# A change to a kernel

A Trainium2 kernel in Tile. Each change is traced through the code before it is run; then its result is given, and at the end why.

## The inputs

From the reference program:

~~~python
D_MODEL = 1024
BATCH = 1
SEQ = 1024
DEPTH = 1
RWKV_WIDTH = D_MODEL // 2
RWKV_HEAD = 64
RWKV_HEADS = RWKV_WIDTH // RWKV_HEAD
DECAY_RANK = 64
AAA_RANK = 64
GATE_RANK = 128
RWKV_SPLITS = (RWKV_WIDTH, 2 * RWKV_WIDTH, 3 * RWKV_WIDTH,
               3 * RWKV_WIDTH + DECAY_RANK, 3 * RWKV_WIDTH + DECAY_RANK + AAA_RANK)
N_RWKV_COLS = 3 * RWKV_WIDTH + DECAY_RANK + AAA_RANK + GATE_RANK
LNX_EPS = 64e-5
S5_WIDTH = D_MODEL // 2
S5_GROUP = 16
S5_GROUPS = S5_WIDTH // S5_GROUP
S5_STATE = 64
STEP_MIN = 1e-3
STEP_MAX = 1e-1
N_IN_COLS = N_RWKV_COLS + S5_WIDTH + 2 * D_MODEL
D_FF = 256 * ((8 * D_MODEL // 3 + 255) // 256)
CONV_WIDTH = 3
NORM_EPS = 1e-6
kernel_name = 'hybrid_rwkv7_s5_gated_merge_convffn'
~~~

The reference program's inputs, by name, type and shape:

~~~text
x: float32 [1, 1024, 1024]
norm_mix_pre: float32 [1, 1024]
norm_mix_post: float32 [1, 1024]
norm_ffn_pre: float32 [1, 1024]
norm_ffn_post: float32 [1, 1024]
w_in: float32 [1, 1024, 4352]
b_gate: float32 [1, 2048]
rwkv_shift_mu: float32 [1, 1792]
rwkv_w0: float32 [1, 512]
rwkv_w2: float32 [1, 64, 512]
rwkv_a0: float32 [1, 512]
rwkv_a2: float32 [1, 64, 512]
rwkv_g2: float32 [1, 128, 512]
rwkv_k_k: float32 [1, 512]
rwkv_k_a: float32 [1, 512]
rwkv_r_k: float32 [1, 8, 64]
rwkv_lnx_w: float32 [1, 512]
rwkv_lnx_b: float32 [1, 512]
s5_a_re: float32 [1, 32, 64]
s5_a_im: float32 [1, 32, 64]
s5_b_re: float32 [1, 32, 64, 16]
s5_b_im: float32 [1, 32, 64, 16]
s5_c_re: float32 [1, 32, 16, 64]
s5_c_im: float32 [1, 32, 16, 64]
s5_d: float32 [1, 512]
s5_log_step: float32 [1, 32]
s5_w_glu: float32 [1, 512, 512]
s5_b_glu: float32 [1, 512]
w_branch_rwkv: float32 [1, 512, 1024]
w_branch_s5: float32 [1, 512, 1024]
w_out: float32 [1, 1024, 1024]
ffn_w_up: float32 [1, 1024, 5632]
ffn_conv_w: float32 [1, 3, 5632]
ffn_conv_b: float32 [1, 5632]
ffn_w_down: float32 [1, 2816, 1024]
~~~

## The kernel

This version passes the check below. Parts that the changes do not touch are left out, as marked.

~~~python
import math
from contextlib import ExitStack
import numpy as np
import concourse.bass as bass
import concourse.tile as tile
from concourse import mybir
F32 = mybir.dt.float32
F32R = mybir.dt.float32r
I32 = mybir.dt.int32
AF = mybir.ActivationFunctionType
ALU = mybir.AluOpType
AX = mybir.AxisListType
PSUM = bass.MemoryType.PSUM
DRAM = bass.MemoryType.DRAM
D = 1024
T = 1024
NK = D // 128
NH = 8
HD = 64
FT = 22
# ... lines 21 to 26 stand in the diff
for _n, _c in (("g_mix_pre", 8), ("g_mix_post", 8), ("g_ffn_pre", 8), ("g_ffn_post", 8),
               ("b_gate", 16), ("mu", 14), ("w0", 4), ("a0", 4), ("k_k", 4), ("k_a", 4),
               ("r_k", 4), ("lnx_w", 4), ("lnx_b", 4), ("b_glu", 4),
               ("cw0", 44), ("cw1", 44), ("cw2", 44), ("cb", 44)):
    VEC[_n] = (_o, _c)
    _o += _c
# ... lines 33 to 39 stand in the diff
NCST = _o
def _constants():
    c = np.zeros((128, NCST), np.float32)
    def put(name, a):
        o, n = CST[name]
        c[:, o:o + n] = a
# ... lines 46 to 52 stand in the diff
    for lane in range(128):
        for i in range(8):
            x[lane, i, 4 * i + lane // 32] = 1
    put("xinit", x.reshape(128, 256))
    put("smask", np.broadcast_to((np.arange(512) % 64 != 0)[None, :], (128, 512)))
    return c
class Kern:
    def __init__(self, tc, a, out, dbg=None):
        self.tc, self.nc, self.a, self.out = tc, tc.nc, a, out
        self.dbg = dbg or {}
        self.n = 0
        tc.cur_priority += 1000000
    def dump(self, name, ap):
        if name in self.dbg:
            self.nc.sync.dma_start(self.dbg[name], ap)
    def nm(self, s):
        self.n += 1
        return f"{s}_{self.n}"
    def t4(self, shape):
        return self.s5p.tile(list(shape), F32, tag="T4", name=self.nm("t4"), bufs=NT4)
    def t2(self, dt=F32, shape=(128, 512)):
        return self.work.tile(list(shape), dt, tag="T2", name=self.nm("t2"))
    def ev(self, shape=(128, 512)):
        return self.evp.tile(list(shape), F32, tag="ev", name=self.nm("ev"))
    def mmp(self):
        return self.ps.tile([128, 1024], F32, tag="mm", name=self.nm("mm"), bufs=2)
    def gmp(self):
        if self.tail:
            self.flip = not self.flip
            return self.mmp()[:, 0:512] if self.flip else self.chp()
        return self.ps.tile([128, 512], F32, tag="gm", name=self.nm("gm"), bufs=self.ngm)
    def rp(self, shape=(128, 512)):
        return self.ps.tile(list(shape), F32, tag="rp", name=self.nm("rp"), bufs=2)
    def chp(self, par=None):
        tag = "ch" if par is None else f"ch{par}"
        return self.ps.tile([128, 512], F32, tag=tag, name=self.nm("ch"), bufs=2)
    def chk(self, bufs=2):
        return self.psx.tile([128, 1024], F32, tag="chk", name=self.nm("chk"), bufs=bufs)
    def chb(self):
        return self.psx.tile([128, 512], F32, tag="chb", name=self.nm("chb"), bufs=2)
    def vec(self, name, i):
        o, _ = VEC[name]
        return self.vecs[:, o + i:o + i + 1]
    def cst(self, name):
        o, n = CST[name]
        return self.csts[:, o:o + n]
    def rsqrt(self, x, n, tag):
        nc = self.nc
        V = nc.vector
        y = self.small.tile([128, n], F32, tag=tag + "y", name=self.nm("rsy"), bufs=2)
        h = self.small.tile([128, n], F32, tag=tag + "h", name=self.nm("rsh"), bufs=2)
        yi = y.bitcast(I32)
        V.tensor_scalar(yi, x.bitcast(I32), 1, None, ALU.logical_shift_right)
        V.tensor_scalar(yi, yi, -1.0, float(0x5F3759DF), ALU.mult, ALU.add)
        for _ in range(3):
            V.tensor_tensor(h, y, y, ALU.mult)
            V.scalar_tensor_tensor(h, h, -0.5, x, ALU.mult, ALU.mult)
            V.scalar_tensor_tensor(y, h, 1.5, y, ALU.add, ALU.mult)
        return y
    def load_w(self, *srcs):
        nc = self.nc
        wh, wl = [], []
        with self.tc.high_priority(HPW):
            for src in srcs:
                for o in range(0, src.shape[1], 512):
                    n = min(512, src.shape[1] - o)
                    h = self.wp.tile([128, 512], F32R, tag="wh", name=self.nm("wh"), bufs=NWH)
                    l = self.wp.tile([128, 512], F32R, tag="wl", name=self.nm("wl"), bufs=NWL)
                    f = self.wp.tile([128, 512], F32, tag="wf", name=self.nm("wf"), bufs=NWF)
                    nc.sync.dma_start(f[:, :n], src[:, o:o + n])
                    nc.scalar.copy(h[:, :n], f[:, :n])
                    nc.vector.tensor_tensor(l[:, :n], f[:, :n], h[:, :n].bitcast(F32), ALU.subtract)
                    wh.append(h)
                    wl.append(l)
        return wh, wl
    def mm3_steps(self, ps, w, wk, xh, xl):
        wh, wl = w
        n = len(xh)
        for k in range(n):
            j = wk + k
            self.open += (k == 0) - (k == n - 1)
            o = slice(j % 4 * 128, j % 4 * 128 + 128)
            a, b = wh[j // 4][:, o], wl[j // 4][:, o]
            mm = self.nc.tensor.matmul
            mm(ps, a, xh[k], start=k == 0, stop=False)
            mm(ps, a, xl[k], start=False, stop=False)
            mm(ps, b, xh[k], start=False, stop=k == n - 1)
            yield 0.68
    def mm3(self, *args):
        for _ in self.mm3_steps(*args):
# ... lines 143 to 178 left out
    def split(self, hi, lo, x, eng=None):
        self.nc.scalar.copy(hi, x)
# ... lines 181 to 189 left out
    def sumsq(self, ss, sq, first):
        for tb in range(4):
            self.nc.tensor.matmul(ss[:, tb:tb + 1], sq[:, tb * 128:(tb + 1) * 128], self.ones1,
                                  start=first and tb == 0, stop=True, skip_group_check=True)
# ... lines 194 to 203 left out
    def rstd(self, ss, eps, scale):
        v = self.small.tile([128, 4], F32, tag="rv", name=self.nm("rv"), bufs=2)
        self.nc.vector.tensor_scalar(v, ss[:, :4], scale, eps, ALU.mult, ALU.add)
        return self.rsqrt(v, 4, "nr")
    def spread(self, bc, y):
        for tb in range(4):
            self.nc.tensor.matmul(bc[:, tb * 128:(tb + 1) * 128], y[:, tb:tb + 1].to_broadcast([128, 128]),
                                  self.cst("ident"), start=tb == 0, stop=True, skip_group_check=True)
    def setup(self):
# ... lines 213 to 215 left out
        nc.gpsimd.dma_start(self.csts[:, 0:128], self.a["cst"][:, 0:128])
        nc.gpsimd.dma_start(self.vecs, self.a["vec"])
        nc.gpsimd.dma_start(self.csts[:, 128:NCST], self.a["cst"][:, 128:NCST])
# ... lines 219 to 238 left out
    def s5_setup(self):
        nc, V = self.nc, self.nc.vector
# ... lines 241 to 243 left out
        with self.tc.tile_pool(reuse_waits="tile", name="s5tmp", bufs=1) as pool:
# ... lines 245 to 268 left out
            def exp_parts(x):
# ... lines 270 to 279 left out
                for kk in (k1, k2):
                    i = sm(dt=I32)
                    V.tensor_scalar(i, kk, 127.0, 2.0 ** 23, ALU.add, ALU.mult)
# ... lines 283 to 297 left out
            C2 = float(np.round((TWO_PI - C1) * 2 ** 20) / 2 ** 20)
# ... lines 299 to 350 left out
            def halves(top, bot, name):
                y = c.tile([128, 32], F32, name=name)
                for (x, sg), sl in ((top, slice(0, 64)), (bot, slice(64, 128))):
                    V.tensor_scalar(y[sl], x[sl], float(sg), None, ALU.mult)
# ... lines 355 to 363 left out
            ar = c.tile([128, 9, 32], F32, name="s5ar")
            ai = c.tile([128, 9, 32], F32, name="s5ai")
            nc.gpsimd.memset(ar[:, 0, :], 1.0)
            nc.gpsimd.memset(ai[:, 0, :], 0.0)
            V.tensor_tensor(ar[:, 1, :], r, co, ALU.mult)
            V.tensor_tensor(ai[:, 1, :], r, si, ALU.mult)
            for w in (1, 2, 4):
                br = ar[:, w:w + 1, :].to_broadcast([128, w, 32])
                bi = ai[:, w:w + 1, :].to_broadcast([128, w, 32])
                xr_, xi_ = ar[:, 1:w + 1, :], ai[:, 1:w + 1, :]
# ... lines 374 to 377 left out
                V.tensor_tensor(ar[:, w + 1:2 * w + 1, :], t1, t2, ALU.subtract)
# ... lines 379 to 383 left out
            s["ar"], s["ai"] = ar, ai
            q1 = c.tile([128, 9, 32], F32, name="s5q1")
            q2 = c.tile([128, 9, 32], F32, name="s5q2")
            V.tensor_copy(q1[0:64], ar[0:64])
            V.tensor_scalar(q1[64:128], ai[64:128], -1.0, None, ALU.mult)
            V.tensor_scalar(q2[0:64], ai[0:64], -1.0, None, ALU.mult)
            V.tensor_scalar(q2[64:128], ar[64:128], -1.0, None, ALU.mult)
# ... lines 391 to 393 left out
    def s5_load(self, b):
        g8 = slice(b * 8, b * 8 + 8)
# ... lines 396 to 400 left out
    def s5_tables(self, b, d):
        nc, V, G, A = self.nc, self.nc.vector, self.nc.gpsimd, self.nc.scalar
        s, a = self.s5, self.a
        g8 = slice(b * 8, b * 8 + 8)
        mm = nc.tensor.matmul
        def bc_c(x):
            return x[:, g8].unsqueeze(2).to_broadcast([128, 8, 16])
        bre, bim, cre, cim = self.s5w[b]
        def small():
            return self.s5p.tile([128, 8, 16], F32, tag="sml", bufs=6, name=self.nm("sml"))
        def lin(out, x, p, y, q, op, eng):
            t1, t2 = small(), small()
# ... lines 413 to 415 left out
        bb, bw, bx = small(), small(), small()
# ... lines 417 to 421 left out
        for t, x, p in ((w, bw, s["ar"]), (wt, bx, s["ai"])):
            V.tensor_tensor(t.rearrange("p g j c -> p j g c"), x.unsqueeze(1).to_broadcast([128, 8, 8, 16]),
                            p[:, 0:8, g8].unsqueeze(3).to_broadcast([128, 8, 8, 16]), ALU.mult)
# ... lines 425 to 427 left out
        cb = self.s5p.tile([128, 8, 9, 16], F32, tag="cb", name=self.nm("cb"), bufs=2)
        def tab(eng, t, x, q, j0):
            eng.tensor_tensor(t[:, :, j0:9, :].rearrange("p g j c -> p j g c"), x.unsqueeze(1).to_broadcast([128, 9 - j0, 8, 16]),
                              q[:, j0:9, g8].unsqueeze(3).to_broadcast([128, 9 - j0, 8, 16]), ALU.mult)
# ... lines 432 to 435 left out
        tab(V, cb, cre, s["q2"], 1)
        tab(V, ct2, cim, s["q1"], 1)
        V.tensor_tensor(cb[:, :, 1:9, :], cb[:, :, 1:9, :], ct2[:, :, 1:9, :], ALU.subtract)
        yield 0, T_TAB if b else T_TAB0
        wT = self.s5p.tile([128, 8, 3, 64], F32, tag="wT", name=self.nm("wT"))
        ps = self.chk().rearrange("p (g n) -> p g n", n=128)
        for g in range(8):
            nc.tensor.transpose(ps[:, g], w[:, g], self.cst("ident"))
        A.copy(wT[:, :, 0:2, :], ps.rearrange("p g (a n) -> p g a n", n=64))
# ... lines 445 to 447 left out
        G.memset(kpad[:, :, 0:7, :], 0.0)
        ps = self.chk().rearrange("p (g n) -> p g n", n=128)
        for g in range(8):
            mm(ps[0:16, g], bb[:, g, :], ca[:, g, 0:8, :], start=g % 4 == 0, stop=True, skip_group_check=True)
        A.copy(kpad[:, :, 7:15, :], ps[0:16].rearrange("p g (j c) -> p g j c", c=16))
        dg = self.s5p.tile([16, 8, 16], F32, tag="dg", name=self.nm("dg"))
        o, _ = CST["ident"]
        V.tensor_tensor(dg, self.csts[0:16, o:o + 16].unsqueeze(1).to_broadcast([16, 8, 16]),
                        s["d"][:, g8].unsqueeze(2).to_broadcast([16, 8, 16]), ALU.mult)
        V.tensor_tensor(kpad[:, :, 7, :], kpad[:, :, 7, :], dg, ALU.add)
        toep = self.t4(shape=(128, 8, 8, 16))
        for i in range(8):
            nc.sync.dma_start(toep[16 * i:16 * i + 16], kpad[:, :, i:i + 8, :])
        cs, sn, ph = self.t4(shape=(128, 8, 128)), self.t4(shape=(128, 8, 128)), self.t4(shape=(128, 8, 128))
        nrow = self.cst("nrow").unsqueeze(1).to_broadcast([128, 8, 128])
        def bc_n(x):
            return x[:, g8].unsqueeze(2).to_broadcast([128, 8, 128])
        V.tensor_tensor(ph, nrow, bc_n(s["fh"]), ALU.mult)
        V.tensor_scalar(cs, ph, MAGIC, -MAGIC, ALU.add, ALU.add)
        V.tensor_tensor(ph, ph, cs, ALU.subtract)
        V.tensor_tensor(sn, nrow, bc_n(s["fl"]), ALU.mult)
        V.tensor_tensor(ph, ph, sn, ALU.add)
        V.tensor_scalar(cs, ph, MAGIC, -MAGIC, ALU.add, ALU.add)
        V.tensor_tensor(ph, ph, cs, ALU.subtract)
        A.activation(cs, ph, AF.Abs)
        A.activation(sn, ph, AF.Sin, scale=SIN_SCALE)
        A.activation(cs, cs, AF.Sin, bias=self.hpi, scale=-SIN_SCALE)
        d.update(ca=ca, cb=cb, cs=cs, sn=sn, toep=toep, wT=wT)
        yield 1.8, T_TRIG
    def s5_batch(self, b, d, ys):
        nc, V, G, A = self.nc, self.nc.vector, self.nc.gpsimd, self.nc.scalar
        s = self.s5
        mm = nc.tensor.matmul
        ca, cb, cs, sn, toep, wT = (d[n] for n in ("ca", "cb", "cs", "sn", "toep", "wT"))
        u8 = self.u8[b]
        z = self.t4(shape=(128, 8, 128))
        G.memset(z[:, :, 0:1], 0.0)
        rot = self.t4(shape=(128, 8, 128))
        yield 0, T_US
        p1, p2 = (self.chk().rearrange("p (g n) -> p g n", n=128) for _ in range(2))
        for p, o in ((p1, 0), (p2, 1)):
            for g in range(8):
                mm(p[:, g], wT[:, g, o:o + 2, :], u8[:, g, :], start=g % 4 == 0, stop=True, skip_group_check=True)
        r2 = self.t4(shape=(128, 8, 128))
        V.tensor_tensor(rot, p1, cs, ALU.mult)
        V.tensor_tensor(r2, p2, sn, ALU.mult)
        V.tensor_tensor(rot, rot, r2, ALU.add)
        for g in range(8):
            gg = b * 8 + g
            V.tensor_tensor_scan(z[:, g, 1:128], s["rho"][:, gg:gg + 1].to_broadcast([128, 127]),
                                 rot[:, g, 0:127], 0.0, ALU.mult, ALU.add)
        V.tensor_tensor(rot, z, sn, ALU.mult)
        V.tensor_tensor(z, z, cs, ALU.mult)
        y8 = self.t4(shape=(128, 8, 128))
        yield 3.6, T_SCAN
        ps = self.chk().rearrange("p (g n) -> p g n", n=128)
        for g in range(8):
            mm(ps[:, g], toep[:, g], u8[:, g, :], start=g % 4 == 0, stop=False, skip_group_check=True)
            mm(ps[:, g], ca[:, g, 1:9, :], z[:, g, :], start=False, stop=False, skip_group_check=True)
            mm(ps[:, g], cb[:, g, 1:9, :], rot[:, g, :], start=False, stop=True, skip_group_check=True)
        A.copy(y8, ps)
        nc.sync.dma_start(ys.rearrange("j c g n -> (j c) g n"), y8)
        yield 5.4, 0
    def rwkv_setup(self):
        nc = self.nc
        self.S = [self.rk.tile([128, 2, 64], F32, name=f"S{g}") for g in range(2)]
        for g in range(2):
            nc.gpsimd.memset(self.S[g], 0.0)
    def tg(self, tag, bufs, shape=(128, 512), dt=F32, pool=None):
        return (pool or self.rk).tile(list(shape), dt, tag=tag, name=self.nm(tag), bufs=bufs)
    def rwkv_tiles(self, d, g, th):
        d.update(g=g, th=th)
        pool = self.rk if g else self.rka
        d["ar"] = self.tg("ar", 1, (128, 2, 8, 128), pool=pool)
        d["bk"] = self.tg("bk", 1, (128, 2, 8, 128), pool=self.rka)
        d["gr"] = self.tg("gr", 1, (128, 2, 8, 2, 128), pool=pool)
        d["v"] = {}
        d["pt"] = self.tg("pt", 2, (128, 8, 2))
        d["md"] = self.dram.tile([2, 2, 16, 32, 32], F32, tag="md", name=self.nm("md"), bufs=3)
        d["bv"] = self.dram.tile([2, 128, 512], F32, tag="bv", name=self.nm("bv"), bufs=3)
    def rwkv_front(self, d, u):
        nc, V, G, A = self.nc, self.nc.vector, self.nc.gpsimd, self.nc.scalar
        mm = nc.tensor.matmul
# ... lines 531 to 537 stand in the diff
            return x.rearrange("p (c t) -> p c t", t=64)
        def ld(src):
            t = self.tg("ld", NLD)
            nc.sync.dma_start(t, src[:, o])
            return t
        k, tz, ta = (ld(x) for x in (self.RKV[4 + p], self.TZ[p], self.TA[p]))
        A.activation(kk, k, AF.Square, scale=self.vec("k_k", p))
        yield 0, T_LD
        st = self.rp((128, 4, 2))
        for tb in range(4):
            mm(st[:, tb], kk[:, tb * 128:(tb + 1) * 128], self.cst("ones_bd")[:, 0:128:64], start=tb == 0, stop=True,
               skip_group_check=True)
        sv = self.small.tile([128, 8], F32, tag="sv", name=self.nm("sv"), bufs=2)
        V.tensor_scalar(sv, st.rearrange("p a b -> p (a b)"), 1e-24, None, ALU.max)
        y = self.rsqrt(sv, 8, "pr")
        G.tensor_scalar(tz, tz, 1.0, 1.0, ALU.add, ALU.mult)
        V.tensor_tensor_scan(tz, self.cst("smask"), tz, 0.0, ALU.mult, ALU.add)
        G.memset(pe[:, :, 0:1], 1.0)
        A.activation(pe[:, :, 1:65], c64(tz), AF.Exp, scale=-0.5 * CDEC)
        A.activation(tz, tz, AF.Exp, scale=0.5 * CDEC)
        G.tensor_copy(d["pt"][:, :, u], pe[:, :, 64])
        r = ld(self.RKV[p])
        yield 0.9, T_KN, 1.5
        kb = self.rp()
        A.copy(c64(yb), y.unsqueeze(2).to_broadcast([128, 8, 64]))
# ... lines 563 to 590 stand in the diff
        V.tensor_tensor(r, pb, v, ALU.mult)
        nc.gpsimd.dma_start(d["bv"][u], r)
        d["v"][u] = v
        yield 0.55, 1.5
    def rwkv_nat(self, d):
        nc, A = self.nc, self.nc.scalar
        mm = nc.tensor.matmul
        ident = self.cst("ident")
# ... lines 599 to 605 stand in the diff
                ps = self.rp((128, 4, 128))
                for c in range(4):
                    nc.tensor.transpose(ps[:, c], d["bk"][:, u, 4 * q + c], ident)
                A.copy(d["bkn"][:, u, 4 * q:4 * q + 4], ps)
                yield 0.5, 0
                ps = self.rp((128, 4, 128))
                for c in range(4):
# ... lines 613 to 621 stand in the diff
        mt = self.tg("mt", 1, (128, 2, 1024), pool=self.rka)
        x = self.tg("x", 1, (128, 2, 8, 32), pool=self.rka)
        for rr in range(4):
            nc.gpsimd.dma_start(mt[32 * rr:32 * rr + 32], d["md"].rearrange("u b c q t -> (b c) u (q t)"))
        A.copy(x, self.cst("xinit").rearrange("p (s t) -> p s t", t=32).unsqueeze(1).to_broadcast([128, 2, 8, 32]))
        mt = mt.rearrange("p u (q t) -> p u q t", t=32)
        for q in range(31):
            ns, m = q // 4 + 1, 31 - q
            tm = self.tg("tm", 1, (128, 256), pool=self.rka)
            tv = tm[:, :2 * ns * m].rearrange("p (u s t) -> p u s t", t=m, u=2)
            V.tensor_tensor(tv, x[:, :, 0:ns, q:q + 1].to_broadcast([128, 2, ns, m]),
                            mt[:, :, q:q + 1, q + 1:32].to_broadcast([128, 2, ns, m]), ALU.mult)
            V.tensor_tensor(x[:, :, 0:ns, q + 1:32], x[:, :, 0:ns, q + 1:32], tv, ALU.add)
        xds = self.dram.tile([32, 2, 8, 4, 32], F32, tag="xd", name=self.nm("xd"), bufs=2)
        for rr in range(4):
# ... lines 637 to 670 stand in the diff
        mm = nc.tensor.matmul
# ... lines 672 to 709 stand in the diff
        o = slice(th * 512, th * 512 + 512)
        final = th == 1 and d["g"] == 1
        ts = []
        def factors(u):
            r = []
            for src in (d["bv"][u], self.TG[2 * d["g"] + u][:, o]):
                t = self.tg("ld", NLD)
                (G if final else nc.sync).dma_start(t, src)
                r.append(t)
            return r
        if final:
            ts = [factors(u) for u in range(2)]
        yn = d["yn"].rearrange("p c u h i -> p (c u h) i")
        mean = self.small.tile([128, 16], F32, tag="lm", name=self.nm("lm"), bufs=2)
        V.tensor_reduce(mean, yn, AX.X, ALU.add)
        V.tensor_scalar(mean, mean, 1.0 / 64, None, ALU.mult)
        V.tensor_tensor(yn, yn, mean.unsqueeze(2).to_broadcast([128, 16, 64]), ALU.subtract)
        var = self.small.tile([128, 16], F32, tag="lv", name=self.nm("lv"), bufs=2)
        for j in range(2):
            sq = self.tg("ld", NLD, (128, 8, 64))
            A.activation(sq, yn[:, 8 * j:8 * j + 8], AF.Square)
            V.tensor_reduce(var[:, 8 * j:8 * j + 8], sq, AX.X, ALU.add)
        V.tensor_scalar(var, var, 1.0 / 64, 64e-5, ALU.mult, ALU.add)
        y = self.rsqrt(var, 16, "or")
        V.tensor_tensor(yn, yn, y.unsqueeze(2).to_broadcast([128, 16, 64]), ALU.mult)
        yield 0, T_LN
        for u in range(2):
            p = 2 * d["g"] + u
            ps = self.rp((128, 4, 128))
            for c in range(4):
                nc.tensor.transpose(ps[:, c], d["yn"][:, c, u], self.cst("ident"))
            y1 = self.tg("ld", NLD)
            A.activation(y1, ps.rearrange("p c t -> p (c t)"), AF.Identity, bias=self.vec("lnx_b", p),
                         scale=self.vec("lnx_w", p))
            for t, op in zip(ts[u] if final else factors(u), (ALU.add, ALU.mult)):
                V.tensor_tensor(y1, y1, t, op)
            if final:
                self.br[p] = self.pair(1, p)
                self.split(*self.br[p], y1)
            else:
                nc.sync.dma_start(self.YR[p][:, o], y1)
            yield 0.5, 0
    def inproj(self, *jobs):
        ws = [self.load_w(self.a["w_in"][mt]) for mt, _ in jobs]
        for th in range(2):
            for w, (_, use) in zip(ws, jobs):
                ps = self.gmp()
                yield from self.mm3_steps(ps, w, 0, [h[0] for h in self.h[th]], [h[1] for h in self.h[th]])
                use(th, ps)
    def load_x(self, th, pool):
        xs = []
        for k in range(NK):
            x = pool.tile([128, 512], F32, name=self.nm("x"), tag="x", bufs=16)
            self.nc.sync.dma_start(x, self.a["x"][k * 128:k * 128 + 128, th * 512:th * 512 + 512])
            xs.append(x)
        return xs
    def norm(self, th, xs, pool):
        nc = self.nc
        ss = self.chk()[:, 0:512]
        yield 0, T_X
        for k in range(0, NK, 2):
            sq = [pool.tile([128, 512], F32, tag="sq", name=self.nm("sq"), bufs=4) for _ in range(2)]
            for i in range(2):
                nc.scalar.activation(sq[i], xs[k + i], AF.Square)
            nc.vector.tensor_tensor(sq[0], sq[0], sq[1], ALU.add)
            self.sumsq(ss, sq[0], k == 0)
            yield 0.9, 1.0
        bc = self.chk()[:, 0:512]
        self.spread(bc, self.rstd(ss, 1e-6, 1.0 / D))
        rbc = pool.tile([128, 512], F32, tag="rbc", name=self.nm("rbc"), bufs=1)
        nc.scalar.copy(rbc, bc)
        h = []
        for k in range(NK):
            nc.vector.scalar_tensor_tensor(xs[k], xs[k], self.vec("g_mix_pre", k), rbc, ALU.mult, ALU.mult)
            h.append(self.hsplit(xs[k], k, self.hp[th], eng=nc.gpsimd if k % 2 else nc.vector))
        self.h[th] = h
        yield 1.7, 5.0
    def shifted(self, ps, mt, th):
        V = self.nc.vector
        y = self.ev()
        mu = self.vec("mu", mt)
        self.nc.scalar.activation(y, ps, AF.Identity, scale=self.mu1[:, mt:mt + 1])
# ... lines 792 to 809 left out
    def lowrank(self, xs, js):
        nc = self.nc
        for j, hb, dst in js:
            w = self.load_w(self.a["w_lr"][j])
            for th in range(2):
                for p in range(4):
# ... lines 816 to 818 left out
                    if hb is None:
                        nc.scalar.copy(t, ps)
# ... lines 821 to 829 left out
    def mix_in(self):
        def mixed(a, b, n):
            for i, c in enumerate(a):
# ... lines 833 to 856 left out
    def s5_in(self, bs):
        w = [self.load_w(self.a["w_in"][14 + b]) for b in bs]
        for th in range(2):
            for b in bs:
# ... lines 861 to 863 left out
                self.nc.scalar.copy(y.rearrange("p i n -> p n i"), ps.rearrange("p (n j) -> p n j", j=8)[:, :, ::-1])
# ... lines 865 to 870 left out
    def pair(self, where, k):
        hp = self.hp[where]
# ... lines 873 to 879 left out
    def s5_split(self, hi, lo, y):
        r = [x.rearrange("p (n j) -> p n j", j=8) for x in (hi, lo)]
        self.nc.scalar.copy(r[0], y)
# ... lines 883 to 886 left out
        ps = self.gmp()
        yield from self.mm3_steps(ps, w, 0, [x[0] for x in xs], [x[1] for x in xs])
        t3 = t.rearrange("p (n j) -> p n j", j=8)
        nc.scalar.activation(t, ps, AF.Tanh, bias=self.hb["b_glu"][:, m:m + 1], scale=0.5)
# ... lines 891 to 896 left out
        ps = self.gmp()
        yield from self.mm3_steps(ps, w, 0, [b[0] for b in br], [b[1] for b in br])
        nc.vector.scalar_tensor_tensor(out, t, 1.0, ps, ALU.add, ALU.mult)
    def merge(self, mg):
# ... lines 901 to 903 left out
        for k in range(4):
            y = self.tg("ld", NLD)
# ... lines 906 to 909 left out
        def inputs():
            for b in range(4):
                y = self.s5_y(self.tg("ld", NLD, s8), b, 0)
# ... lines 913 to 946 left out
        def tile(m):
            self.br5[m] = self.slots("eb", m)
            yield from self.glu_tile(m, xs, self.et(), lambda: self.s5_y(self.et(s8), m, 1), self.br5[m])
# ... lines 950 to 986 left out
    def post_norm(self, src, y, th, gain, resid, store, squares=None):
        nc = self.nc
        o = slice(th * 512, th * 512 + 512)
# ... lines 990 to 1005 left out
        if squares is not None:
            yield 0, T_N2 if th else T_N5
            for i, x in enumerate(sq if th else sq[-1:]):
                self.sumsq(squares, x, i == 0)
                yield 0.5, T_N4
    def outproj_tile(self, th, m, mg, mx):
        nc, hp = self.nc, self.hp[th]
        w = self.load_w(self.a["w_out"][m])
        ps = self.gmp()
        yield from self.mm3_steps(ps, w, 0, [x[0] for x in mg], [x[1] for x in mg])
        y = hp.tile([128, 512], F32, tag=f"hl{m}", name=self.nm("mx"), bufs=1)
        nc.scalar.copy(y, ps)
# ... lines 1018 to 1057 left out
        V = self.nc.vector
# ... lines 1059 to 1071 left out
    def conv1(self, ps, i, th):
# ... lines 1073 to 1075 left out
        nc.scalar.activation(y, ps, AF.Identity, bias=self.vec("cb", i), scale=self.vec("cw2", i))
# ... lines 1077 to 1086 left out
        ps = self.gmp()
        yield from self.mm3_steps(ps, w, 0, [h[0] for h in self.h[th]], [h[1] for h in self.h[th]])
# ... lines 1089 to 1100 left out
    def fast_weights(self, i, a1):
        nc, V, hp = self.nc, self.nc.vector, self.hp[1]
        L, R = slice(0, 512), slice(512, 1024)
# ... lines 1104 to 1123 left out
    def product(self, ps, w, xs, first):
        (wh, wl), o = w
        mm = self.nc.tensor.matmul
        for k, (xh, xl) in enumerate(xs):
            c = slice(o + k * 128, o + k * 128 + 128)
            mm(ps, wh[:, c], xh, start=first and k == 0, stop=False, skip_group_check=True)
            mm(ps, wh[:, c], xl, start=False, stop=False, skip_group_check=True)
            mm(ps, wl[:, c], xh, start=False, stop=k == 3, skip_group_check=True)
    def fast_up(self, begun):
        V, A = self.nc.vector, self.nc.scalar
        b22 = self.h[1][4:8]
        xs = {3: b22, 4: self.T[3], 5: self.T[0], 6: self.T[1], 7: self.T[2]}
        def keep(n, i, ps):
            t = self.hp[1].tile([128, 512], F32, tag=f"h{'hl'[i % 2]}{n}", name=self.nm("p"), bufs=1)
            A.copy(t, ps)
            return t
        def conv2(z, i):
            y = self.upt("y", bufs=3)
            A.activation(y, z, AF.Identity, bias=self.vec("cb", i), scale=self.vec("cw2", i))
# ... lines 1143 to 1145 left out
        def finish(d):
            i = d["i"]
            self.product(d["b"], d["w"][4], xs[4], False)
            A.copy(d["val"][:, 0:512], d["b"])
# ... lines 1150 to 1154 left out
        def first(i, d):
            d["p1"] = keep(0, i, d["b"])
            V.tensor_tensor(d["gate"][:, 0:512], d["p1"], d["a"], ALU.add)
        def room(d):
            d["gate"], d["val"] = [self.upt(n, bufs=2) for n in ("zg", "zv")]
        def middle(i, d):
            d["c"] = self.mmp()[:, 0:512]
            self.product(d["b"], d["w"][6], xs[6], False)
            d["u2"] = keep(1, i, d["b"])
            self.product(d["c"], d["w"][5], xs[5], True)
            self.product(d["b"], d["w"][7], xs[7], False)
            u3 = keep(2, i, d["b"])
# ... lines 1167 to 1188 left out
    def begin(self, i, w):
        d = dict(i=i, w=w, a=self.chp(), b=self.rp())
# ... lines 1191 to 1193 left out
    def down(self, dq0, dqf, dqt, dqa, dqs, dqb):
        nc, V, A = self.nc, self.nc.vector, self.nc.scalar
        mm = nc.tensor.matmul
# ... lines 1197 to 1201 left out
        def cache(tag, g):
            n = len(groups[g])
            pool = {"A": dq0 if g < 4 else dqt, "T": dqt, "S": dqa, "B": dqa if g < 3 else dqb}[tag]
            return pool.tile([128, 512 * n], F32, tag=f"{tag}{g}", name=self.nm(tag), bufs=1)
        def a_(t, mh, kh, g):
            for q, k in enumerate(groups[g]):
                nc.sync.dma_start(t[:, q * 512:q * 512 + 512], self.a["w_down"][kh * HF + k][:, mh * 512:mh * 512 + 512])
            return t
        def b_(t, kh, th, g):
            for q, k in enumerate(groups[g]):
# ... lines 1212 to 1215 left out
        cA, cT, cS, cB = [[None] * ng for _ in range(4)]
# ... lines 1217 to 1231 left out
        def p1(g):
# ... lines 1233 to 1236 left out
        def p2(g):
            o = operands(g, a_(stage(g), 0, 1, g), b_(stage(g), 1, 0, g))
            cS[g] = a_(cache("S", g), 1, 0, g)
# ... lines 1240 to 1264 left out
        def step(op, q, m, ps, start, stop):
            (wh, wl), (xh, xl) = op
            c, x = slice(q * 512 + m * 128, q * 512 + m * 128 + 128), slice(q * 512, q * 512 + 512)
            mm(ps, wh[:, c], xh[:, x], start=start, stop=False, skip_group_check=True)
            mm(ps, wh[:, c], xl[:, x], start=False, stop=False, skip_group_check=True)
            mm(ps, wl[:, c], xh[:, x], start=False, stop=stop, skip_group_check=True)
        def bank(m):
            return self.ps.tile([128, 512], F32, tag=f"d{m}", name=self.nm("d"), bufs=1)
        def product(prep, ps, first, evict, between=lambda g: None):
            for g in range(ng):
# ... lines 1275 to 1279 left out
                for q, m in qm:
                    step(op, q, m, ps[m], first and g == 0 and q == 0, g == ng - 1 and q == n - 1)
                    if g == ng - 1 and q == n - 1:
                        evict(m)
# ... lines 1284 to 1308 left out
        f = [[None] * NK for _ in range(2)]
        b, x = [bank(m) for m in range(4)], [bank(4 + m) for m in range(4)]
        def keep1(m):
            f[0][m] = ft(f"p{m}")
            A.copy(f[0][m], b[m])
# ... lines 1314 to 1316 left out
        def keep2(m):
            f[1][m] = ft(f"q{m}")
            A.copy(f[1][m], b[m])
        def c22(m):
            y = f[1][4 + m] = ft(f"r{m}")
            A.copy(y, b[m])
            add(y, y, x[m])
        def c21(m):
            y = f[0][4 + m] = ft(f"s{m}")
            A.copy(y, b[m])
# ... lines 1327 to 1336 left out
        def middle(g):
# ... lines 1338 to 1342 left out
            elif g == 1:
# ... lines 1344 to 1346 left out
                A.copy(d["bc"], bc)
# ... lines 1348 to 1351 left out
        product(p1, b, True, keep1)
# ... lines 1353 to 1365 left out
    def build(self):
        tc, nc = self.tc, self.nc
        with tc.tile_pool(reuse_waits="tile", name="const", bufs=1) as self.const, tc.tile_pool(reuse_waits="tile", name="small", bufs=1) as self.small, \
# ... lines 1369 to 1382 left out
            psum = dict(bufs=1, space=PSUM)
            with tc.manual_schedule(engines={mybir.EngineType.PE}), \
                    tc.tile_pool(reuse_waits="tile", name="pad", bufs=1, side="right") as pad:
                self.nc.gpsimd.memset(pad.tile([128, 40], F32, name="pad"), 0.0)
                with tc.tile_pool(reuse_waits="tile", name="hp0", bufs=1, side="right") as hp0, \
                        tc.tile_pool(reuse_waits="tile", name="hp1", bufs=1, side="right") as hp1, ExitStack() as tops:
                    self.hp = (hp0, hp1)
                    with ExitStack() as low:
# ... lines 1391 to 1403 left out
                        self.y1, self.T = [None] * NK, [[] for _ in range(4)]
# ... lines 1405 to 1407 left out
                        for j, _ in enumerate(self.parts(self.first_units(1), 4)):
# ... lines 1409 to 1413 left out
                    with tc.tile_pool(reuse_waits="tile", name="upz", bufs=1) as upz, tc.tile_pool(reuse_waits="tile", name="ups", bufs=1) as ups, \
                            tc.tile_pool(reuse_waits="tile", name="upr", bufs=1) as upr, tc.tile_pool(reuse_waits="tile", name="upy", bufs=1) as upy:
                        self.up = dict(zg=upz, zv=upz, h0=upz, s=ups, h1=ups, l1=ups, h2=ups, l2=ups, r1=upr, r2=upr,
# ... lines 1417 to 1425 left out
    def parts(self, gen, n):
        for i, _ in enumerate(gen):
# ... lines 1428 to 1437 left out
    def front_half(self):
# ... lines 1439 to 1444 left out
        with tc.tile_pool(reuse_waits="tile", name="lxp", bufs=4) as self.lxp, tc.tile_pool(reuse_waits="tile", name="s5c", bufs=1) as self.s5c, \
# ... lines 1446 to 1449 left out
            with tc.tile_pool(reuse_waits="tile", name="xp", bufs=1) as xp:
                with tc.high_priority(HPN):
# ... lines 1452 to 1456 left out
                    for _ in self.norm(0, xs[0], xp):
# ... lines 1458 to 1464 left out
            with tc.tile_pool(reuse_waits="tile", name="s5p", bufs=1) as self.s5p:
                self.s5d = [{} for _ in range(4)]
# ... lines 1467 to 1471 left out
        with tc.tile_pool(reuse_waits="tile", name="rk", bufs=1) as self.rk, tc.tile_pool(reuse_waits="tile", name="evb", bufs=NEV) as self.evp, \
# ... lines 1473 to 1475 left out
            self.ds = [{} for _ in range(4)]
# ... lines 1477 to 1493 left out
    def prep_lane(self, u):
        for i, d in enumerate(self.ds):
# ... lines 1496 to 1506 left out
    def chain_lane(self, mg):
        for i, d in enumerate(self.ds):
# ... lines 1509 to 1527 left out
T_KN, T_BK, T_GR, T_INV, T_LV, T_CH, T_LN = 5.0, 9.0, 2.5, 44.0, 1.0, 0.8, 11.0
# ... lines 1529 to 1533 left out
NLD = 10
# ... lines 1535 to 1554 left out
_INS = ("x", "w_in", "vec", "cst", "w_lr", "w_glu", "w_br", "w_out", "w_up", "w_down",
        "s5_a", "s5_ls", "s5_b", "s5_c", "s5_d")
def _layout(i):
    i = {k: np.asarray(v) for k, v in i.items()}
    f = {k: v[0] for k, v in i.items()}
    p = np.arange(512).reshape(4, 8, 16).transpose(0, 2, 1).reshape(-1)
    q = np.arange(f["w_in"].shape[1])
# ... lines 1562 to 1565 left out
    def tiles(w):
        k, m = w.shape
        return np.ascontiguousarray(w.reshape(k // 128, 128, m // 128, 128).transpose(2, 1, 0, 3)).reshape(m // 128, 128, k)
    vec = {"g_mix_pre": f["norm_mix_pre"], "g_mix_post": f["norm_mix_post"], "g_ffn_pre": f["norm_ffn_pre"],
# ... lines 1570 to 1572 left out
           "cw0": f["ffn_conv_w"][0], "cw1": f["ffn_conv_w"][1], "cw2": f["ffn_conv_w"][2], "cb": f["ffn_conv_b"]}
    vec = np.concatenate([vec[n].reshape(-1, 128).T for n in VEC], axis=1)
    z = np.zeros((64, 512), np.float32)
    lr = np.stack([np.concatenate([f["rwkv_w2"], z]), np.concatenate([z, f["rwkv_a2"]]), f["rwkv_g2"]])
    def dup(*xs):
        return np.stack([np.concatenate([x, x]) for x in xs])
    return {
        "x": np.ascontiguousarray(f["x"].T), "w_in": tiles(f["w_in"]), "vec": np.ascontiguousarray(vec),
        "cst": _constants(), "w_lr": lr, "w_glu": tiles(f["s5_w_glu"]),
        "w_br": np.stack([tiles(f["w_branch_rwkv"]), tiles(f["w_branch_s5"])]), "w_out": tiles(f["w_out"]),
        "w_up": tiles(f["ffn_w_up"]), "w_down": np.ascontiguousarray(f["ffn_w_down"].reshape(FT, 128, D)),
        "s5_a": dup(f["s5_a_re"].T, f["s5_a_im"].T),
        "s5_ls": np.ascontiguousarray(np.broadcast_to(f["s5_log_step"][None], (128, 32))),
        "s5_b": dup(f["s5_b_re"].transpose(1, 0, 2), f["s5_b_im"].transpose(1, 0, 2)),
        "s5_c": dup(f["s5_c_re"].transpose(2, 0, 1), f["s5_c_im"].transpose(2, 0, 1)),
        "s5_d": np.ascontiguousarray(f["s5_d"].reshape(32, 16).T),
    }
def kernel(**inputs):
# ... lines 1591 to 1595 left out
    for name in _INS:
        a = np.ascontiguousarray(lay[name])
# ... lines 1598 to 1603 left out
    return np.ascontiguousarray(np.asarray(r.results[0]["out_0_dram"]).T).reshape(1, T, D)
~~~

## The check

Each version is built for the chip and then run in the instruction-level simulator with its race detector on. The run must end, and the outputs must be finite and agree with the reference within bounds. A version can fail by a data race, a semaphore race, a deadlock, NaN or inf, wrong values, a read of memory that it has not written, or a refusal by the build. The simulator fills memory that was never written with NaN and refuses most reads of bytes that still belong to an earlier tile. Tile gives a tile its slot at its first write; tiles of one tag take their slots in the order in which the code first writes them, while other ready work may be reordered; a deadlock over slots is found when the kernel is built. The race detector takes semaphore waits and drains, with what follows from them, as order. Queue order serves between TensorE's matmuls and transposes, except in the row-tile case below; on another engine it does not order a compute instruction's write after an earlier compute instruction's read, whatever the distance. It also counts as data races, when nothing orders them, two engines on one PSUM bank and 32-partition quadrant, reads included; two matmuls from different row tiles of one tiling mode into one bank and quadrant; and two Pool instructions in which different Q7 cores both read or both write the same 16 partitions, the cores being counted from each operand's start partition. A wait on an engine's compute instruction covers its earlier compute instructions. Most reads of SBUF or PSUM bytes last written under another tensor's name are refused, padding included.

## Change 1, to the kernel above

~~~diff
--- before.py
+++ after.py
@@ -21,6 +21,7 @@
 CDEC = math.exp(-0.5)
 MAGIC = 1.5 * 2.0 ** 23
 TWO_PI = 2.0 * math.pi
+HS = (slice(0, 64), slice(64, 128))
 SIN_SCALE = 6.2831845
 VEC = {}
 _o = 0
@@ -33,7 +34,7 @@
 NVEC = _o
 CST = {}
 _o = 0
-for _n, _c in (("ident", 128), ("gmask", 128), ("ones_bd", 128), ("nrow", 128),
+for _n, _c in (("ident", 128), ("gmask", 256), ("ones_bd", 128), ("nrow", 128),
                ("xinit", 256), ("smask", 512)):
     CST[_n] = (_o, _c)
     _o += _c
@@ -46,7 +47,8 @@
     p = np.arange(128)
     put("ident", np.eye(128))
     s, t = (p % 64)[:, None], (p % 64)[None, :]
-    put("gmask", np.where(p[None, :] < 64, s < t, s <= t))
+    g = np.where(p[None, :] < 64, s < t, s <= t)
+    put("gmask", np.concatenate([g, g[:, (p + 64) % 128]], axis=1))
     put("ones_bd", (p[:, None] // 64) == (p[None, :] // 64))
     put("nrow", np.broadcast_to(p[None, :], (128, 128)))
     x = np.zeros((128, 8, 32))
@@ -531,7 +533,7 @@
         o = slice(d["th"] * 512, d["th"] * 512 + 512)
         p = 2 * d["g"] + u
         ar, bk = d["ar"][:, u], d["bk"][:, u]
-        ar0, ar1, bk0, bk1 = ar[:, :, 0:64], ar[:, :, 64:128], bk[:, :, 0:64], bk[:, :, 64:128]
+        ar0, ar1, bk0, bk1 = [[x[HS[h], :, HS[h ^ j]] for h in range(2)] for x in (ar, bk) for j in range(2)]
         gf = d["gr"][:, u].rearrange("p c h t -> p (c h t)")
         kk, yb, pe = gf[:, 0:512], gf[:, 512:1024], gf[:, 1024:1544].rearrange("p (c t) -> p c t", t=65)
         def c64(x):
@@ -563,28 +565,31 @@
         for tb in range(4):
             nc.tensor.transpose(kb[:, tb * 128:(tb + 1) * 128], yb[:, tb * 128:(tb + 1) * 128], self.cst("ident"))
         V.scalar_tensor_tensor(kk, k, self.vec("k_k", p), kb, ALU.mult, ALU.mult)
-        V.scalar_tensor_tensor(ar0, c64(kk), -1.0, pe[:, :, 0:64], ALU.mult, ALU.mult)
-        G.tensor_tensor(ar1, c64(r), pe[:, :, 1:65], ALU.mult)
+        for h, sl in enumerate(HS):
+            V.scalar_tensor_tensor(ar0[h], c64(kk)[sl], -1.0, pe[sl, :, 0:64], ALU.mult, ALU.mult)
+            G.tensor_tensor(ar1[h], c64(r)[sl], pe[sl, :, 1:65], ALU.mult)
         V.scalar_tensor_tensor(kk, ta, 1.0, kk, ALU.add, ALU.mult)
-        V.scalar_tensor_tensor(bk0, c64(kk), 0.5, c64(tz), ALU.mult, ALU.mult)
         G.tensor_scalar(ta, ta, self.ka_h[:, p:p + 1], self.ka_1[:, p:p + 1], ALU.mult, ALU.add)
         G.tensor_tensor(ta, ta, k, ALU.mult)
-        G.tensor_tensor(bk1, c64(ta), c64(tz), ALU.mult)
+        for h, sl in enumerate(HS):
+            V.scalar_tensor_tensor(bk0[h], c64(kk)[sl], 0.5, c64(tz)[sl], ALU.mult, ALU.mult)
+            G.tensor_tensor(bk1[h], c64(ta)[sl], c64(tz)[sl], ALU.mult)
         v = ld(self.RKV[8 + p])
         yield 0.5, T_BK
-        gm = self.cst("gmask").unsqueeze(1).to_broadcast([128, 4, 128])
+        gm = [self.cst("gmask")[:, x].unsqueeze(1).to_broadcast([128, 4, 128]) for x in (slice(0, 128), slice(128, 256))]
         for q in range(2):
             ps = [self.rp((128, 4, 128)) for h in range(2)]
             for c in range(4 * q, 4 * q + 4):
                 for h, sl in ((0, slice(0, 64)), (1, slice(64, 128))):
                     mm(ps[h][:, c % 4], bk[sl, c], ar[sl, c], start=c % 4 == 0, stop=True, skip_group_check=True)
             for h in range(2):
-                V.tensor_tensor(d["gr"][:, u, 4 * q:4 * q + 4, h], ps[h], gm, ALU.mult)
+                V.tensor_tensor(d["gr"][:, u, 4 * q:4 * q + 4, h], ps[h], gm[h], ALU.mult)
             yield 1.8, T_GR
-        g16 = d["gr"][:, u].rearrange("p c h t -> p (c h) t")
         for blk in range(2):
-            sl = slice(32 * blk, 32 * blk + 32)
-            nc.gpsimd.dma_start(d["md"][u, blk].rearrange("c q t -> q c t"), g16[sl, :, sl])
+            md = d["md"][u, blk].rearrange("(c h) q t -> h q c t", h=2)
+            for h in range(2):
+                sl = slice(64 * h + 32 * blk, 64 * h + 32 * blk + 32)
+                nc.gpsimd.dma_start(md[h], d["gr"][sl, u, :, h, sl])
         V.scalar_tensor_tensor(r, r, self.vec("r_k", p), ta, ALU.mult, ALU.mult)
         pb = self.rp()
         mm(pb, self.cst("ones_bd"), r, start=True, stop=True)
@@ -599,7 +604,6 @@
         o = slice(d["th"] * 512, d["th"] * 512 + 512)
         d["bkn"] = self.tg("bkn", 1, (128, 2, 8, 128))
         d["UV"] = self.tg("UV", 1, (128, 8, 2, 2, 64))
-        nc.gpsimd.memset(d["UV"][0:64], 0.0)
         for u in range(2):
             v = d["v"][u]
             for q in range(2):
@@ -613,9 +617,11 @@
                     b = 4 * q + c
                     if b == 0:
                         mm(ps[64:128, c], v[:, 0:64], ident, start=True, stop=True, skip_group_check=True)
+                        mm(ps[0:64, c], v[:, 448:512], ident, start=True, stop=True, skip_group_check=True)
                     else:
                         nc.tensor.transpose(ps[:, c], v[:, 64 * b - 64:64 * b + 64], ident)
-                A.copy(d["UV"][64:128, 4 * q:4 * q + 4, :, u], ps[64:128].rearrange("p c (h i) -> p c h i", i=64))
+                for h in range(2):
+                    A.copy(d["UV"][HS[1 - h], 4 * q:4 * q + 4, h, u], ps[HS[1 - h], :, HS[h]])
                 yield 0.5, 0.8
     def rwkv_inv(self, d):
         nc, V, A = self.nc, self.nc.vector, self.nc.scalar
@@ -637,34 +643,36 @@
             nc.gpsimd.dma_start(xds.rearrange("p u s r t -> p (u s) r t")[:, :, rr],
                                 x[32 * rr:32 * rr + 32].rearrange("p u s t -> p (u s) t"))
         for u in range(2):
-            xd = xds[:, u]
-            g16 = d["gr"][:, u].rearrange("p c h t -> p (c h) t")
             for blk in range(2):
-                sl = slice(32 * blk, 32 * blk + 32)
-                nc.gpsimd.dma_start(g16[sl, :, sl], xd[16 * blk:16 * blk + 16].rearrange("c s r t -> (s r) c t"))
+                xd = xds[16 * blk:16 * blk + 16, u].rearrange("(c h) s r t -> h (s r) c t", h=2)
+                for h in range(2):
+                    sl = slice(64 * h + 32 * blk, 64 * h + 32 * blk + 32)
+                    nc.gpsimd.dma_start(d["gr"][sl, u, :, h, sl], xd[h])
     def rwkv_level(self, d):
         A, V = self.nc.scalar, self.nc.vector
         mm = self.nc.tensor.matmul
-        g16 = [d["gr"][:, u].rearrange("p c h t -> p (c h) t") for u in range(2)]
+        gr = d["gr"]
         p0 = self.chk(1).rearrange("p (u c t) -> p u c t", u=2, t=32)
         p0, p1 = [p0[:, u] for u in range(2)], [self.chb().rearrange("p (c t) -> p c t", t=32) for u in range(2)]
-        xz = [self.tg("ld", NLD)[0:64].rearrange("p (c t) -> p c t", t=32) for u in range(2)]
-        for u in range(2):
-            V.transpose(xz[u][0:32], g16[u][0:32, :, 0:32])
+        xz = self.tg("ld", NLD).rearrange("p (u c t) -> p u c t", u=2, t=32)
+        top, bot = [[slice(64 * h + o, 64 * h + o + 32) for h in range(2)] for o in (0, 32)]
+        for h, sl in enumerate(top):
+            V.transpose(xz[sl].rearrange("p u c t -> p (u c) t"), gr[sl, :, :, h, sl].rearrange("p u c t -> p (u c) t"))
         yield 0, T_LT
-        steps = ((lambda u, c: mm(p1[u][32:64, c], g16[u][0:32, c, 32:64], xz[u][0:32, c], start=c == 0, stop=True,
-                                  skip_group_check=True),
-                  lambda u: A.copy(xz[u][32:64], p1[u][32:64])),
-                 (lambda u, c: mm(p0[u][0:32, c], xz[u][32:64, c], g16[u][32:64, c, 32:64], start=c == 0, stop=True,
-                                  skip_group_check=True),
-                  lambda u: A.copy(g16[u][0:32, :, 32:64], p0[u][0:32])))
+        kw = dict(stop=True, skip_group_check=True)
+        steps = ((lambda u, c, h: mm(p1[u][bot[h], c], gr[top[h], u, c, h, bot[h]], xz[top[h], u, c], start=c == 0, **kw),
+                  lambda u, h: A.copy(xz[bot[h], u], p1[u][bot[h], 0:8])),
+                 (lambda u, c, h: mm(p0[u][top[h], c], xz[bot[h], u, c], gr[bot[h], u, c, h, bot[h]], start=c == 0, **kw),
+                  lambda u, h: A.copy(gr[top[h], u, :, h, bot[h]], p0[u][top[h], 0:8])))
         for step, evict in steps:
             for u in range(2):
-                for c in range(16):
-                    step(u, c)
-                    if c % 8 == 7:
-                        yield 0.4, 0.3, 2.0
-                evict(u)
+                for c in range(8):
+                    for h in range(2):
+                        step(u, c, h)
+                    if c % 4 == 3:
+                        yield 0.3, 0.3, 2.0
+                for h in range(2):
+                    evict(u, h)
             yield 0, T_LV
     def rwkv_chain(self, d):
         nc, V, A = self.nc, self.nc.vector, self.nc.scalar
@@ -672,38 +680,41 @@
         S, pt, UV, gr, ar, bkn = self.S[d["g"]], d["pt"], d["UV"], d["gr"], d["ar"], d["bkn"]
         d["yn"] = self.tg("yn", 1, (128, 4, 2, 2, 64))
         kw = dict(stop=True, skip_group_check=True)
-        uh = [(u, h) for h in range(2) for u in range(2)]
+        uh = [(u, h, HS[h], HS[1 - h]) for u in range(2) for h in range(2)]
         for c in range(8):
+            slot = (c, (c + 1) % 8)
             py = self.chk(1).rearrange("p (h n) -> p h n", h=2)[:, :, 0:128].rearrange("p h (u i) -> p h u i", i=64)
             cb = self.chb()
-            pu = cb[0:64, 0:256].rearrange("p (h u i) -> p h u i", u=2, i=64)
-            psn = cb[:, 256:384].rearrange("p (u i) -> p u i", i=64)
+            pu, psn = [cb[:, o:o + 128].rearrange("p (u i) -> p u i", i=64) for o in (0, 256)]
             for u in range(2):
-                for h in (1, 0):
-                    sl = slice(64 * h, 64 * h + 64)
-                    mm(py[:, h, u], ar[sl, u, c], S[sl, u], start=u == 0, **kw)
-            for u, h in uh:
-                mm(py[0:64, h, u], gr[:, u, c, h, 0:64], UV[:, c, h, u], start=False, **kw)
-            p1 = self.small.tile([64, 2, 2, 64], F32, tag="p1", name=self.nm("p1"), bufs=1)
-            A.copy(p1, py[0:64])
+                for _, h, sl, ot in uh[0:2]:
+                    mm(py[sl, h, u], ar[sl, u, c, sl], S[sl, u], start=u == 0, **kw)
+                for _, h, sl, ot in uh[0:2]:
+                    mm(py[sl, h, u], gr[ot, u, c, h, sl], UV[ot, slot[h], h, u], start=False, **kw)
+            p1 = self.small.tile([128, 2, 64], F32, tag="p1", name=self.nm("p1"), bufs=1)
+            for h, sl in enumerate(HS):
+                A.copy(p1[sl], py[sl, h])
             spt = self.small.tile([128, 2, 64], F32, tag="spt", name=self.nm("spt"), bufs=1)
             for u in range(2):
                 A.mul(spt[:, u], S[:, u], pt[:, c, u:u + 1])
-            yield 1.25, T_CH
-            for j, (u, h) in enumerate(uh):
-                mm(pu[:, h, u], gr[0:64, u, c, h, 0:64], p1[:, h, u], start=j == 0, **kw)
-            V.tensor_copy(UV[0:64, c], pu)
-            yield 0.5, T_CH
-            for u, h in uh:
-                mm(py[64:128, h, u], gr[:, u, c, h, 64:128], UV[:, c, h, u], start=False, **kw)
+            yield 0.45, T_CH
+            for u, h, sl, ot in uh:
+                mm(pu[sl, u], gr[sl, u, c, h, sl], p1[sl, u], start=u == 0, **kw)
+            for u, h, sl, ot in uh:
+                mm(py[ot, h, u], ar[sl, u, c, ot], S[sl, u], start=u == 0, **kw)
+            V.tensor_copy(UV[0:64, slot[0], 0], pu[0:64])
+            A.copy(UV[64:128, slot[1], 1], pu[64:128])
+            yield 0.45, T_CH
+            for u, h, sl, ot in uh:
+                mm(py[ot, h, u], gr[:, u, c, h, ot], UV[:, slot[h], h, u], start=False, **kw)
             o = 64 * (c % 2)
-            A.copy(d["yn"][o:o + 64, c // 2].rearrange("p u h i -> p h u i"), py[64:128])
-            for u, h in uh:
-                mm(psn[64 * h:64 * h + 64, u], bkn[:, u, c, 64 * h:64 * h + 64], UV[:, c, h, u],
-                   start=u == 0 and h == 1, **kw)
+            for h in range(2):
+                A.copy(d["yn"][o:o + 64, c // 2, :, h], py[HS[1 - h], h])
+            for u, h, sl, ot in uh:
+                mm(psn[sl, u], bkn[:, u, c, sl], UV[:, slot[h], h, u], start=False, **kw)
             for u in range(2):
                 V.scalar_tensor_tensor(S[:, u], psn[:, u], pt[:, c, u:u + 1], spt[:, u], ALU.mult, ALU.add)
-            yield 0.9, T_CH
+            yield 0.65, T_CH
     def rwkv_out(self, d):
         th = d["th"]
         nc, V, G, A = self.nc, self.nc.vector, self.nc.gpsimd, self.nc.scalar
~~~

### Trace

1. The hunks, in order.
   - `HS` is added, two 64-partition slices.
   - `gmask` widens from 128 to 256 columns, its second half being `g[:, (p + 64) % 128]`.
   - `rwkv_front`: `ar0, ar1, bk0, bk1` become per-head half-partition views. The Vector and Pool products are split per head, the mask becomes per head, and the `md` stores are split per head.
   - `rwkv_nat`: the `UV` memset goes. A matmul into `ps[0:64, c]` for block 0 is added, and the evictions go to `UV[HS[1 - h], ...]`.
   - `rwkv_inv`: the reload from `xds` is split per head.
   - `rwkv_level`: one `xz` tile replaces two. 32x32 matmuls run on `top`/`bot` quadrants, with `p0` and `p1` in PSUM.
   - `rwkv_chain`: `py` (tag `chk`), `cb` (tag `chb`), `p1` and `UV` are all re-indexed by head.

2. `gmask`. Head 0 keeps A columns at 0:64 and R columns at 64:128. For head 1, `x[HS[1], :, HS[1 ^ 0]]` puts `ar0` at columns 64:128 and `ar1` at 0:64. Its mask columns 0:64 are `g[:, 64:128]`, which is `s <= t`, and columns 64:128 are `s < t`. Rows enter only as `p % 64`, so swapping `bk0` and `bk1` does not matter. `CST` offsets are computed and `NCST` follows. The growth is 512 bytes per partition.

3. Split products in `rwkv_front`. For h = 1 all operands of `V.scalar_tensor_tensor(ar0[h], c64(kk)[sl], -1.0, pe[sl, :, 0:64], ...)` start at partition 64, so they share a quadrant. Every half of `ar` and `bk` is written: h = 0 writes columns 0:64 and 64:128 of partitions 0:64, and h = 1 the same columns of 64:128.
   The Pool forms raise a question. `G.tensor_tensor(ta, ta, k, ALU.mult)` starts at partition 0, so core 4 has 64-79. `G.tensor_tensor(bk1[h], c64(ta)[sl], ...)` with h = 1 starts at 64, and by the check's counting core 0 then has 64-79. The Trainium skill's GPSIMD page says consecutive Pool instructions are no barrier between cores. A wait here would come from Tile, and the printed lines do not show whether Tile emits one on a Pool-to-Pool dependency. This stays possible, not settled.

4. `md` and `xds`. `(c h)` with h inner has 16 entries, and `md[h]` is `[32, 8, 32]`. The source `gr[sl, u, :, h, sl]` is `[32, 8, 32]` as well. For h = 1, blk = 1, `sl` is 96:128: strictly masked rows and columns of head 1's B-by-A block, as required. The reload writes the same block in the same order.

5. `rwkv_nat`. For b = 3, `transpose(ps[:, 3], v[:, 128:256])` puts chunk 2 on partitions 0:64 and chunk 3 on 64:128. Head 0 takes 64:128 into slot 3, which is chunk 3. Head 1 takes 0:64 into slot 3, which is chunk 2, so head 1's chunk c sits in slot c + 1. For b = 0, `v[:, 448:512]` gives chunk 7 on 0:64, in slot 0. With `slot = (c, (c + 1) % 8)`, c = 0 reads (0, 1) and c = 7 reads (7, 0).
   Is anything read unwritten now that the memset is gone? The first chain product that reads `UV` reads `UV[ot, slot[h], h, u]`, the V half only. The U halves are written by `V.tensor_copy(UV[0:64, slot[0], 0], ...)` and `A.copy(UV[64:128, slot[1], 1], ...)` before the 128-row reads. Closed by those two lines.

6. `rwkv_level`. `xz` holds 2·8·32 = 512 columns, and both `V.transpose` operands are `[32, 16, 32]`. In step one, rows 0:32 write partitions 32:64 and rows 64:96 write 96:128. Those are different quadrants, so different row tiles do not share a bank and quadrant. In step two, rows 32:64 write 0:32 and rows 96:128 write 64:96, again separate. The starts at c == 0 clear only their own quadrant. The evictions read 8 blocks, all written.

7. `rwkv_chain`, values. `py` keeps head h in its own 2 KiB bank, because `chk` has 1024 fp32 columns split by h. At c = 0, u = 0, the first product clears that bank's quadrants `sl`, and the `gr[ot, ...]` product adds to it. At u = 1 the columns are 64:128 with clear bits, so the first product overwrites and the second adds. For `pu` and `psn` in `cb`, the `pu` start clears the bank on quadrants `sl`; `psn` with `start=False` finds columns 256:384 clear and overwrites. The indices are consistent at c = 0, 3 and 7.

8. `rwkv_chain`, row tiles. With u = 0, the TensorE order is:
   - A0: `mm(py[sl, h, u], ar[sl, u, c, sl], S[sl, u], ...)`, h = 0: operand rows 0:64, output partitions 0:64, bank 0.
   - A1: h = 1: operand rows 64:128, output partitions 64:128, bank 1.
   - B0: `mm(py[sl, h, u], gr[ot, u, c, h, sl], UV[ot, slot[h], h, u], start=False, **kw)`, h = 0: operand rows 64:128, output partitions 0:64, bank 0.
   - B1: h = 1: operand rows 0:64, output partitions 64:128, bank 1.

   All four have K = 64 and M = 64, one tiling mode. A0 and B0 come from row tiles 0 and 64 into bank 0, quadrants 0 and 1. A1 and B1 do the same in bank 1, quadrants 2 and 3. B0 even accumulates onto the elements A0 writes.

9. Does anything order A0 before B0? A wait would have to follow from A0's completion. B0's other inputs are `gr` and the V half of `UV`, written by earlier phases that do not depend on A0. The first other-engine reader of `py` is `A.copy(p1[sl], py[sl, h])`, after the whole u loop. A1 between them shares B0's row tile, not A0's, so it gives no order.
   The Trainium skill's PSUM page says different row tiles may not access one bank at once and that software must synchronise them; it records error 1004 at four or more columns, and here there are 64. Tile gives two TensorE instructions queue order only, which is not enough across row tiles.
   In the removed code the second product was `gr[:, u, c, h, 0:64]` with K = 128, another tiling mode, and the two row tiles of the first went to separate banks. That separation has gone.

10. Remaining places in the chain. `py[ot, h, u]` from `ar[sl, u, c, ot]` writes quadrants `ot` of bank h from row tile `sl` only, and the next products there have K = 128. `pu[sl, u]` uses row tile `sl` into quadrants `sl`, so the two heads stay in separate quadrants. The scalar and vector evictions use legal engines and fp32.

11. Weighing. Shapes, masks, slots and written-bits agree. The Pool half-partition products in step 3 are a possible race. The certain fault is step 9: at c = 0, u = 0, unordered matmuls from row tiles 0 and 64 meet in one bank and quadrant, recurring at every c and u. The forecast is a data race reported on `py`.

Verdict before the run: it fails with a data race (chance of passing: 6 in 100).

### Result

The version failed with a data race.

~~~text
PsumBankConflict: PSUM bank conflict (core 0): PE WRITE(chk_718_3572) and the earlier PE WRITE(chk_718_3572) both use PSUM bank 4, partitions 0-31, and nothing orders them: the earlier instruction is PE instruction #1519 and engine PE is only synchronized with PE instructions through #1502. PSUM collision: two Tensor Engine matmuls from different row tiles (stationary operands at SBUF partitions 0 and 64, tiling mode 64x64) write the same PSUM bank quadrant (partitions 0-63 and 0-63) without ordering. The PE array runs different row tiles of one tiling mode concurrently; on trn2 this is NRT error 1004 (PSUM_COLLISION) at 4 or more fp32 columns per matmul and silently wrong sums at 1-2 columns.
Prior Instruction I-3574 :  PE Matmult wait:S[Activation_49]>=230 out=[dt.float32@chk_718_3572_set:[[1024, 64], [1, 64]]] in=[dt.float32@S0_2462_set:[[128, 64], [1, 64]], dt.float32@ar_523_2466_set:[[2048, 64], [1, 64]]] start_tensor_calc=True stop_tensor_calc=True tile_size=(64, 64) tile_position=(0, 0) 
Current Instruction I-3576 :  PE Matmult out=[dt.float32@chk_718_3572_set:[[1024, 64], [1, 64]]] in=[dt.float32@UV_664_3251_set+131072:[[2048, 64], [1, 64]], dt.float32@gr_525_2468_set+262144:[[4096, 64], [1, 64]]] start_tensor_calc=False stop_tensor_calc=True tile_size=(64, 64) tile_position=(64, 0) 
~~~

## Trying a fix

Steps 8 and 9 found it: I-3574 is A0 from row tile 0, I-3576 is B0 from row tile 64, both writing chk_718_3572, bank 4, unordered. The repair must give B0 all 128 rows as before, with the U halves of `UV` zeroed.

~~~diff
--- before.py
+++ after.py
@@ -605,4 +605,5 @@
         d["bkn"] = self.tg("bkn", 1, (128, 2, 8, 128))
         d["UV"] = self.tg("UV", 1, (128, 8, 2, 2, 64))
+        nc.gpsimd.memset(d["UV"], 0.0)
         for u in range(2):
             v = d["v"][u]
@@ -691,5 +692,5 @@
                     mm(py[sl, h, u], ar[sl, u, c, sl], S[sl, u], start=u == 0, **kw)
                 for _, h, sl, ot in uh[0:2]:
-                    mm(py[sl, h, u], gr[ot, u, c, h, sl], UV[ot, slot[h], h, u], start=False, **kw)
+                    mm(py[sl, h, u], gr[:, u, c, h, sl], UV[:, slot[h], h, u], start=False, **kw)
             p1 = self.small.tile([128, 2, 64], F32, tag="p1", name=self.nm("p1"), bufs=1)
             for h, sl in enumerate(HS):
~~~

The second product then runs in another tiling mode than the first, as in the passing kernel, and the first products for one bank and quadrant share a row tile. Each slot's U half is still zero when read and meets finite `gr` rows, so the sum is unchanged. The whole-tile memset starts at partition 0 and adds no space. Risk remains in a later fault of the half-partition Pool work that the race hid; a pass is likely. Chance of passing: 83 in 100.

The patched version passed the check.

The pass confirms that the patch cures the row-tile clash; the patched version was not run on a chip. It gives up two parts of the change: the half-height first value product and the dropped memset. The whole-tile memset also puts the V-half evictions of `rwkv_nat` behind it, though only the U halves need zeros, which is a little more order than needed. The two edits were not tested apart. The sentence that the repair "must" give B0 all 128 rows is too strong: an order from A0's completion to B0, or separate banks for the two products with their sum taken afterwards, would also meet the rule. The printed lines show no other place to mend.

## Why change 1 failed

The rule comes from the Trainium skill's PSUM page: different row tiles of one tiling mode may not write one bank and quadrant together, and queue order does not keep them apart. Before the change, each head's state product stayed in its own bank, and the value product that followed took all 128 rows, which is another tiling mode; the zeroed U rows of `UV` made that harmless to the sum.

A chip would be harmed: each matmul has 64 columns, and the page records error 1004 from four up.

The trace in hindsight. Steps 8 and 9 decided the case, and they hold.

The doubt left in step 3, over `G.tensor_tensor(bk1[h], c64(ta)[sl], ...)` starting at partition 64 after `ta` was written from start 0, is answered for the check: the patched version keeps those lines and passed with the race detector on. The wait behind that is still not printed.

The same pass supports the findings on masks, slots and written-bits in steps 2, 5 and 7, which the failing run left untested. One part of step 5 no longer describes the code: the first value product of the patched version reads the U halves as well, and it is the memset that makes them written.

To carry over. When a matmul is narrowed to part of the rows, list each matmul's stationary start partition and tiling mode against the bank and quadrants it writes, whether or not the columns overlap. Queue order does not keep two row tiles of one tiling mode apart in one bank and quadrant: order them by a wait, give them separate banks or quadrants, or, as this patch does, run one of them in another tiling mode.
